# A change to a kernel

A Trainium2 kernel in raw Bass. Each change is traced through the code before it is run; then its result is given, and at the end why.

## The inputs

From the reference program:

~~~python
D_MODEL = 1024
BATCH = 1
SEQ = 1024
DEPTH = 1
N_META = 16
EPS = 1e-6
MLA_HEADS = 8
Q_LORA_RANK = 384
KV_LORA_RANK = 256
QK_NOPE_DIM = 128
QK_ROPE_DIM = 64
V_HEAD_DIM = 128
MLA_WIDTH = MLA_HEADS * V_HEAD_DIM
ROPE_THETA = 10000.0
Q_BLOCK = 128
HGRN_KEY_DIM = 128
HGRN_HEADS = D_MODEL // HGRN_KEY_DIM
HGRN_VAL_DIM = D_MODEL // HGRN_HEADS
HGRN_K_WIDTH = HGRN_HEADS * HGRN_KEY_DIM
HGRN_V_WIDTH = HGRN_HEADS * HGRN_VAL_DIM
CHUNK = 64
SUB_CHUNK = 16
N_SUB = CHUNK // SUB_CHUNK
HGRN_PAD = CHUNK - N_META
D_FF = -(-8 * D_MODEL // (3 * 256)) * 256
IN_SIZES = [Q_LORA_RANK, KV_LORA_RANK, QK_ROPE_DIM,
            HGRN_K_WIDTH, HGRN_K_WIDTH, HGRN_K_WIDTH, HGRN_V_WIDTH, HGRN_V_WIDTH,
            D_MODEL, D_MODEL]
IN_WIDTH = int(sum(IN_SIZES))
IN_SPLIT = [int(v) for v in np.cumsum(IN_SIZES)[:-1]]
kernel_name = "hybrid_mla_hgrn2_gated_encoder"
_drawn_inputs = setup_inputs
def setup_inputs(seed: int = 0) -> dict:
    key = jax.random.key(seed)
    ks = jax.random.split(key, 20)
    f32 = jnp.float32
    nrm = lambda k, shape, fan_in: jax.random.normal(k, shape, f32) * fan_in ** -0.5
    gain = lambda k, shape: 1.0 + 0.02 * jax.random.normal(k, shape, f32)
    return {
        "x": jax.random.normal(ks[0], (BATCH, SEQ, D_MODEL), f32),
        "meta_tokens": jax.random.normal(ks[1], (N_META, D_MODEL), f32),
        "g_mix_pre": gain(ks[2], (DEPTH, D_MODEL)),
        "w_in": nrm(ks[3], (DEPTH, D_MODEL, IN_WIDTH), D_MODEL),
        "g_cq": gain(ks[4], (DEPTH, Q_LORA_RANK)),
        "g_ckv": gain(ks[5], (DEPTH, KV_LORA_RANK)),
        "w_uq": nrm(ks[6], (DEPTH, Q_LORA_RANK, MLA_HEADS * (QK_NOPE_DIM + QK_ROPE_DIM)), Q_LORA_RANK),
        "w_ukv": nrm(ks[7], (DEPTH, KV_LORA_RANK, MLA_HEADS * (QK_NOPE_DIM + V_HEAD_DIM)), KV_LORA_RANK),
        "lb_logits": 0.1 * jax.random.normal(ks[8], (DEPTH + 1, 2, HGRN_K_WIDTH), f32),
        "g_hgrn": gain(ks[9], (DEPTH, HGRN_VAL_DIM)),
        "w_o": nrm(ks[10], (DEPTH, D_MODEL, D_MODEL), D_MODEL),
        "g_mix_post": gain(ks[11], (DEPTH, D_MODEL)),
        "g_ffn_pre": gain(ks[12], (DEPTH, D_MODEL)),
        "w_gate": nrm(ks[13], (DEPTH, D_MODEL, D_FF), D_MODEL),
        "w_up": nrm(ks[14], (DEPTH, D_MODEL, D_FF), D_MODEL),
        "w_down": nrm(ks[15], (DEPTH, D_FF, D_MODEL), D_FF),
        "g_ffn_post": gain(ks[16], (DEPTH, D_MODEL)),
    }
def setup_inputs(seed=0):
    import zlib
    import numpy as np
    out = dict(_drawn_inputs(seed))
    spreads = {}
    factors = {'meta_tokens': 2.798,
     'g_cq': 8.0,
     'g_ckv': 8.0,
     'lb_logits': 22.475,
     'g_hgrn': 25.128,
     'g_mix_post': 3.428,
     'g_ffn_pre': 3.474,
     'g_ffn_post': 17.473}
    for name, (base, spread) in spreads.items():
        noise = np.random.default_rng([zlib.crc32(name.encode()), seed]).standard_normal(out[name].shape)
        drawn = base * np.exp(spread * noise) if base else spread * noise
        out[name] = __import__('jax').numpy.asarray(drawn.astype(out[name].dtype))
    for name, factor in factors.items():
        out[name] = (out[name] * factor).astype(out[name].dtype)
    return out
~~~

## The kernel

This version passes the check below. Parts that the changes do not touch are left out, as marked.

~~~python
from contextlib import ExitStack
import numpy as np
import concourse.bass as bass
from concourse import mybir
F32 = mybir.dt.float32
F32R = mybir.dt.float32r
U32 = mybir.dt.uint32
ACT = mybir.ActivationFunctionType
ALU = mybir.AluOpType
AX = mybir.AxisListType
P = 128
D = 1024
SEQ = 1024
META = 16
L = SEQ + META
EPS = 1e-6
KT = D // P
HEADS = 8
# ... lines 19 to 22 left out
FT = D_FF // P
# ... lines 24 to 27 left out
HALF = 512
# ... lines 29 to 33 left out
class At:
    def __init__(self, base, j=None, step=1):
        self.base, self.j, self.step = base, j, step
    def count(self, per, k, lag=0):
        n = (self.base - lag) * per + k
        return n if self.j is None else self.j * (per * self.step) + n
    def index(self):
        return self.base if self.j is None else self.j * self.step + self.base
class Signal:
    def __init__(self, sem, per):
        self.sem, self.per = sem, per
    def wait(self, eng, at, k, lag=0):
        n = at.count(self.per, k, lag)
        if at.j is None and n <= 0:
            return
        assert at.j is not None or n > 0
        eng.wait_ge(self.sem, n)
# ... lines 51 to 56 left out
        self.raw, self.hi, self.lo = (sb(f"w_{n}", [P, 2 * KT * P], dt)
                                      for n, dt in (("raw", F32), ("hi", F32R), ("lo", F32R)))
        self.sem_in = [Signal(t.sem(f"w_in{i}"), 3 * 16) for i in range(2)]
        self.hi_done, self.lo_done = Signal(t.sem("w_hi_done"), 6), Signal(t.sem("w_lo_done"), 6)
# ... lines 61 to 72 left out
        def sb(name, shape, dt=F32):
            return c.enter_context(nc.sbuf_tensor(name, shape, dt))
        X = sb("X", [P, KT, L])
        square = [t.raw[:, i * L:(i + 1) * L] for i in range(2)]
        square_sum, rs = t.raw[:, 2 * L:3 * L], t.raw[:, 3 * L:4 * L]
# ... lines 78 to 86 left out
        sem = t.sem
        consts_in, lb_in = sem("consts_in"), sem("lb_in")
        x_in = [sem(f"x_in{k}") for k in range(KT)]
# ... lines 90 to 205 left out
                def weight_lo(part):
                    i = part % 2
                    pool.wait_ge(vw_hi_done, part + 1)
                    pool.tensor_tensor(vw_lo[i], vw_raw[i], vw_hi[i].bitcast(F32), ALU.subtract
                                       ).then_inc(vw_lo_done, 1)
# ... lines 211 to 251 left out
FWD, BWD = 0, 1
# ... lines 253 to 256 left out
        self.after = [sum(len(x) for x in chunks[:s + 1]) for s in range(6)]
# ... lines 258 to 287 left out
def hgrn_heads(nc, t, hn_hi, hn_lo, weights):
    with ExitStack() as c:
        def sb(name, shape, dt=F32):
            return c.enter_context(nc.sbuf_tensor(name, shape, dt))
        w_raw, w_hi, w_lo, w_in, w_hi_done, w_lo_done = weights.of_blocks()
# ... lines 293 to 297 left out
        q, gate = sb("q", [P, SEQ]), sb("gate", [P, SEQ])
# ... lines 299 to 307 left out
        square = sb("o_square", [P, HALF])
        rs = square
        r = sb("r", [P, HALF])
        waited = sb("waited", [P, 1])
        bank = [c.enter_context(nc.psum_tensor(f"h_bank{i}", [P, HALF], F32)) for i in range(8)]
        ends_bank, in_bank, o_bank, u_bank = bank[4:8]
        def signal(name, per):
            return Signal(t.sem(name), per)
# ... lines 316 to 318 left out
        key_done, q_done, gate_done, sums_done = (signal("key_done", 2), signal("q_done", 1),
                                                  signal("gate_done", 2), signal("sums_done", 2))
# ... lines 321 to 325 left out
        o_done, o_squared, o_summed = signal("o_done", 2), signal("o_squared", 2), signal("o_summed", 2)
# ... lines 327 to 342 left out
        def place(dd, name, g=0):
# ... lines 344 to 437 left out
                def weight_hi(p, s):
                    w_in[s % 2].wait(act, p, 16 * (s // 2 + 1))
                    proj_done.wait(act, p, projections(p).after[s - 2] if s >= 2 else 0)
                    act.copy(w_hi[s % 2][:], w_raw[s % 2][:]).then_inc(w_hi_done.sem, 1)
# ... lines 442 to 604 left out
                def weight_lo(p, s):
                    w_hi_done.wait(dve, p, s + 1)
                    dve.tensor_tensor(w_lo[s % 2][:], w_raw[s % 2][:], w_hi[s % 2][:].bitcast(F32),
                                      ALU.subtract).then_inc(w_lo_done.sem, 1)
# ... lines 609 to 722 left out
def dram_head(x, i):
    return x[bass.ds(i, 1)].rearrange("a p n -> (a p) n")
# ... lines 725 to 727 left out
class Latents:
    def __init__(self, t, weights, memory, semaphores):
        def sb(name, shape, dt=F32):
# ... lines 731 to 736 stand in the diff
        self.table = sb("rope_table", [P, L])
        self.weights = (*(x[0] for x in weights.blocks()),
                        signal("aw_in", 16), signal("aw_hi_done", 1), signal("aw_lo_done", 1))
def latents(nc, t, lat):
    with ExitStack() as c:
        def sb(name, shape, dt=F32):
            return c.enter_context(nc.sbuf_tensor(name, shape, dt))
        w_raw = [sb(f"lw_raw{i}", [P, KVT, HALF]) for i in range(2)]
        w_hi = [sb(f"lw_hi{i}", [P, KVT, HALF], F32R) for i in range(2)]
        w_lo = [sb(f"lw_lo{i}", [P, KVT, HALF], F32R) for i in range(2)]
        aw_raw, aw_hi, aw_lo, aw_in, aw_hi_done, aw_lo_done = lat.weights
        TILES = [("ckv", 0), ("ckv", 1), ("cq", 0), ("cq", 1), ("cq", 2)]
# ... lines 749 to 751 left out
        square = {x: sb(f"l_square_{x[0]}{x[1]}", [P, width[x[0]]]) for x in TILES}
        rs = {n: sb(f"rs_{n}", [P, width[n]]) for n in ("ckv", "cq")}
        hi, lo = ({n: lat.parts[n, x] for n in ("ckv", "cq")} for x in ("hi", "lo"))
        turned = sb("kr_turned", [P, L])
        stage = [sb(f"mv_stage{i}", [P, HALF]) for i in range(2)]
        bank = [c.enter_context(nc.psum_tensor(f"l_bank{i}", [P, HALF], F32)) for i in range(8)]
        sum_banks = {"cq": bank[3:5], "ckv": bank[5:8]}
        sem = t.sem
        w_in, table_in = [sem(f"lw_in{i}") for i in range(2)], sem("table_in")
        w_hi_done, w_lo_done = sem("lw_hi_done"), sem("lw_lo_done")
# ... lines 762 to 770 left out
        with nc.Block() as block:
# ... lines 772 to 798 left out
                def weight_hi(b):
                    act.wait_ge(w_in[b], 16)
                    act.copy(w_hi[b][:], w_raw[b][:]).then_inc(w_hi_done, 1)
# ... lines 802 to 862 left out
            def _(pe):
# ... lines 864 to 877 left out
                for u, (half, tile) in enumerate(units):
# ... lines 879 to 883 left out
                    for k in range(KVT):
                        last = three(pe, bank[5 + u % 3][:], hi["ckv"][:, k, cols], lo["ckv"][:, k, cols],
                                     w_hi[half][:, k, :], w_lo[half][:, k, :], k == 0, k == KVT - 1)
                    last.then_inc(v_done, 1)
def attention_heads(nc, t, weights, lat, used):
# ... lines 889 to 894 stand in the diff
        table = lat.table
        w_raw, w_hi, w_lo, w_in, w_hi_done, w_lo_done = lat.weights
        q_nope = {(x, i): sb(f"q_nope_{x}{i}", [P, HALF], F32R) for x in both_parts for i in range(2)}
# ... lines 898 to 901 left out
        TILES, QS = TT + 1, HALF // P
# ... lines 903 to 910 left out
        sums, sums_tail, inv = ([sb(f"{n}{i}", [P, QS]) for i in range(2)] for n in ("sums", "sums_tail", "inv"))
        minus_scale = sb("minus_scale", [P, 1])
        RING = 3
# ... lines 914 to 920 stand in the diff
        first, second = s_bank[0][:, 0:HALF], s_bank[0][:, HALF:2 * HALF]
        PIECES = [("k", 2 * QT, KVT, ckv, a, w, out) for (a, w), out in zip(CHUNKS3, (first, second, tail_bank[:]))]
# ... lines 923 to 925 left out
        NP_ = len(PIECES)
        OF_SEGMENT = (range(5), range(5, 7))
        BY_ACT = [i for i, piece in enumerate(PIECES) if not piece[0].startswith("rope")]
        def signal(name, per):
            return Signal(t.sem(name), per)
        cleared = t.sem("attention_cleared")
        v_in, v_hi_done, v_lo_done = signal("av_in", 32), signal("av_hi_done", 1), signal("av_lo_done", 1)
        piece_done, piece_hi, piece_read = (signal("a_piece", NP_), signal("a_piece_hi", len(BY_ACT)),
                                            signal("a_read", NP_))
# ... lines 935 to 937 left out
        exp_done, sum_done, inv_done, p_done = (signal(n, 2 * QS) for n in ("exp_done", "sum_done", "inv_done",
                                                                            "p_done"))
# ... lines 940 to 946 stand in the diff
            with eng.Fori(0, HEADS // 2 - 1) as j:
                both(At(2, j, 2), At(1, j, 2))
# ... lines 949 to 954 left out
        with nc.Block() as block:
            @block.sync
            def _(sp):
                for s in used:
                    sp.sem_clear(s)
                def both(p, h):
# ... lines 961 to 969 left out
                    if h is not None:
                        hh = h.index()
                        for i in range(2):
# ... lines 973 to 975 left out
                            sp.dma_start(rec[i][:], dram_head(t.d_r, hh)[:, cols]).then_inc(gate_in[i].sem, 16)
                    if p is not None:
                        w_hi_done.wait(sp, p, 1)
# ... lines 979 to 991 stand in the diff
# ... lines 992 to 1004 left out
                    pool.tensor_tensor(v["lo", par][:], v_raw, v["hi", par][:].bitcast(F32), ALU.subtract
                                       ).then_inc(v_lo_done.sem, 1)
                def both(p, h):
                    for which, (cur, nxt) in enumerate(segments(p, h)):
                        if p is not None:
                            if which == 0:
                                values(p)
                            else:
                                weights(p, 2)
                        if cur is not None:
# ... lines 1015 to 1021 stand in the diff
            def _(act):
                def weights(at, k):
# ... lines 1024 to 1032 left out
                        act.copy(k_nope["hi", par][:, a:a + w], src[:, 0:w]).then_inc(piece_hi.sem, 1)
# ... lines 1034 to 1037 left out
                    act.copy(q_nope["hi", half][:], src).then_inc(piece_hi.sem, 1)
                def fold_high(p, half):
                    fold_done.wait(act, p, half + 1)
                    act.copy(q_rope["hi", half][:], o_bank[:]).then_inc(fold_hi.sem, 1)
# ... lines 1042 to 1045 left out
                    act.copy(v["hi", par][:], v_raw).then_inc(v_hi_done.sem, 1)
# ... lines 1047 to 1056 left out
                def high(cur, k):
                    h, i = cur
                    e = i * TILES + k
                    turn_done.wait(act, h, e + 1)
# ... lines 1061 to 1067 stand in the diff
                                piece(p, i)
# ... lines 1069 to 1073 left out
                    for j in range(QS):
# ... lines 1075 to 1080 left out
                        if j == 1 and p is not None:
                            if which == 0:
# ... lines 1083 to 1088 stand in the diff
                iterations(act, both)
            @block.vector
            def _(dve):
# ... lines 1092 to 1097 left out
                        dve.tensor_tensor(k_nope["lo", par][:, a:a + w], src[:, 0:w],
                                          k_nope["hi", par][:, a:a + w].bitcast(F32),
                                          ALU.subtract).then_inc(piece_read.sem, 1)
# ... lines 1101 to 1103 left out
                        dve.tensor_tensor(q_nope["lo", half][:], src, q_nope["hi", half][:].bitcast(F32),
                                          ALU.subtract).then_inc(piece_read.sem, 1)
# ... lines 1106 to 1112 left out
                    dve.tensor_tensor(q_rope["lo", half][0:ROPE, :], o_bank[0:ROPE, :],
                                      q_rope["hi", half][0:ROPE, :].bitcast(F32), ALU.subtract
                                      ).then_inc(fold_lo.sem, 1)
# ... lines 1116 to 1144 left out
                def low(cur, k):
                    h, i = cur
                    p_hi.wait(dve, h, i * TILES + k + 1)
# ... lines 1148 to 1154 stand in the diff
                    if cur is not None:
# ... lines 1156 to 1159 left out
                    for j in range(QS):
# ... lines 1161 to 1164 left out
                        if nxt is not None:
                            find_shift(nxt, j)
# ... lines 1167 to 1178 stand in the diff
                        segment(cur, nxt, p, which)
                iterations(dve, both)
            @block.tensor
            def _(pe):
# ... lines 1183 to 1250 left out
                def multiply(cur, k, p=None):
                    h, i = cur
                    par = h.base % 2
                    if k == 0:
                        v_lo_done.wait(pe, h, 1)
                        gated.wait(pe, h, i)
                        if p is not None:
                            fold_lo.wait(pe, p, i + 1)
                    p_lo.wait(pe, h, i * TILES + k + 1)
                    three(pe, o_bank[:], v["hi", par][:, k, :], v["lo", par][:, k, :],
                          turned_hi[k % RING][:], turned_lo[k % RING][:], k == 0,
                          k == TILES - 1).then_inc(pv_done.sem, 1)
                def segment(cur, nxt, p, which):
# ... lines 1264 to 1283 left out
                    if cur is not None:
                        multiply(cur, TILES - 1)
                def both(p, h):
# ... lines 1287 to 1293 stand in the diff
        def shared(*tensors):
            with ExitStack() as place:
# ... lines 1296 to 1321 stand in the diff
        y_sum, h_sum = silu, sq_sum
        out_sum_bank, h_sum_bank = bank[2], bank[3]
        sem = t.sem
        w_in = [sem(f"fw_in{i}") for i in range(2)]
# ... lines 1326 to 1332 stand in the diff
        o_scaled, h_done, h_squared, h_added, h_summed, h_rs = (
            sem(n) for n in ("out_scaled", "h_done", "h_squared", "h_added", "h_summed", "h_rs"))
        n_done, n_hi, n_lo, h_out, h_zeroed = sem("n_done"), sem("n_hi"), sem("n_lo"), sem("h_out"), sem("h_zeroed")
        def signal(name, per):
            return Signal(sem(name), per)
        gate_done, up_done, sig_done, silu_done, prod_done, hid_hi, hid_lo = (
            signal(n, 1) for n in ("ffn_gate_done", "ffn_up_done", "ffn_sig_done", "ffn_silu_done",
                                   "ffn_prod_done", "hidden_hi_done", "hidden_lo_done"))
# ... lines 1341 to 1382 left out
        with nc.Block() as block:
            @block.sync
            def _(sp):
# ... lines 1386 to 1406 left out
                def load_out(b):
                    if b > 2:
                        sp.wait_ge(w_hi_done, b - 2)
                        sp.wait_ge(w_lo_done, b - 2)
                    sp.dma_start(w_raw[b % 2][:], t.d["w_out"][b % KT]).then_inc(w_in[b % 2], 16)
# ... lines 1412 to 1426 stand in the diff
                    load_out(b)
# ... lines 1428 to 1453 left out
            def _(pool):
                def add_square(e):
                    m = e % KT
                    if m == 0:
                        return
                    pool.wait_ge(o_squared, e + 1)
                    if m == 1 and e > KT:
                        pool.wait_ge(o_summed, 1)
                    if m > 1:
# ... lines 1463 to 1476 stand in the diff
            def _(act):
                def weight_hi(per, at, s, k):
                    act.wait_ge(w_in[k % 2], landed(per, at, s, k))
                    act.copy(w_hi[k % 2][:], w_raw[k % 2][:]).then_inc(w_hi_done, 1)
                def feed(s):
                    def tile(at, beside):
                        up_done.wait(act, at, 1, lag=1)
                        weight_hi(2, at, s, 1)
                        gate_done.wait(act, at, 1)
                        prod_done.wait(act, at, 1, lag=1)
                        act.activation(silu[:], gate_bank[:], ACT.Sigmoid).then_inc(sig_done.sem, 1)
                        weight_hi(2, at, s, 2)
                        beside()
                        prod_done.wait(act, at, 1)
                        act.copy(hidden["hi"][:, bass.ds(at.index() - s * FT, 1), :],
                                 prod[:].unsqueeze(1)).then_inc(hid_hi.sem, 1)
                    return tile
# ... lines 1494 to 1520 left out
                def weight_hi_out(b):
                    act.wait_ge(w_in[b % 2], 16 * ((b + 1) // 2))
                    if b >= 2:
                        act.wait_ge(o_done, b - 1)
                    act.copy(w_hi[b % 2][:], w_raw[b % 2][:]).then_inc(w_hi_done, 1)
# ... lines 1526 to 1532 left out
                def o_inverse_rms(s):
# ... lines 1534 to 1545 stand in the diff
                    act.copy(h[s][:, m, :], bank[b % 2][:]).then_inc(o_copied, 1)
                    if b >= 2:
                        before = b - 2
                        act.wait_ge(o_added, before // KT * (KT - 1) + max(before % KT, 1))
                    act.activation(square[b % 2][:], bank[b % 2][:], ACT.Square).then_inc(o_squared, 1)
                def square_h(m):
                    act.wait_ge(h_done, m + 1)
                    act.activation(h_square[0][m], h[0][:, m, :], ACT.Square).then_inc(h_squared, 1)
                def normed_hi(m):
                    act.wait_ge(n_done, m + 1)
                    act.copy(acts[0]["hi"][:, m, :], normed[m % 2]).then_inc(n_hi, 1)
                def square_h_step(i, pair):
                    act.wait_ge(h_done, pair.count(2, KT + i + 1))
                    act.wait_ge(h_added, pair.count(2, KT + i - 1))
                    src = h[1][:, bass.ds(pair.index() * 2 + i, 1), :]
                    act.activation(h_square[1][i].unsqueeze(1), src, ACT.Square).then_inc(h_squared, 1)
                def normed_hi_step(i, pair):
                    act.wait_ge(n_done, pair.count(2, KT + i + 1))
# ... lines 1564 to 1574 stand in the diff
                          4: [lambda m=m: normed_hi(m) for m in (0, 1, 2)],
                          5: [lambda m=m: normed_hi(m) for m in (3, 4, 5)],
                          6: [lambda m=m: normed_hi(m) for m in (6, 7)]}
                for b in range(OUT_BLOCKS):
                    if 2 <= b + 1 < OUT_BLOCKS:
                        weight_hi_out(b + 1)
                    elif b + 1 == OUT_BLOCKS:
                        act.wait_ge(o_done, b)
                        weight_hi(2, At(0), 0, 0)
# ... lines 1584 to 1596 stand in the diff
                act.wait_ge(out_added, KT)
# ... lines 1598 to 1601 left out
            def _(dve):
# ... lines 1603 to 1614 left out
                        dve.tensor_tensor(hidden["lo"][:, f, :], prod[:].unsqueeze(1),
                                          hidden["hi"][:, f, :].bitcast(F32), ALU.subtract
                                          ).then_inc(hid_lo.sem, 1)
# ... lines 1618 to 1623 left out
                def finish(i, pair):
# ... lines 1625 to 1628 left out
                    dve.scalar_tensor_tensor(out=y[:, m, :], in0=y[:, m, :], scalar=gain, in1=rs[:].unsqueeze(1),
                                             op0=ALU.mult, op1=ALU.mult).then_inc(f_scaled, 1)
                    dve.wait_ge(f_scaled, pair.count(2, i + 1))
# ... lines 1632 to 1642 stand in the diff
                                             ).then_inc(o_scaled, 1)
                    dve.wait_ge(o_scaled, e)
                    dve.tensor_tensor(h[s][:, m, :], h[s][:, m, :], x_res[:, m, :], ALU.add).then_inc(h_done, 1)
                def add_square(src):
                    dve.tensor_tensor(h_sum[:], h_sum[:], src, ALU.add).then_inc(h_added, 1)
# ... lines 1648 to 1651 left out
                    dve.tensor_tensor(acts[s]["lo"][:, m, :], normed[i].unsqueeze(1),
                                      acts[s]["hi"][:, m, :].bitcast(F32), ALU.subtract).then_inc(n_lo, 1)
# ... lines 1654 to 1681 left out
                def weight_lo_out(b):
# ... lines 1683 to 1695 stand in the diff
                    residual(0, slice(m, m + 1), t.gain("mix_post", m), m + 1)
# ... lines 1697 to 1707 left out
                for m in range(KT + 1):
                    if m < KT:
                        if m >= 2:
                            dve.wait_ge(n_lo, m - 1)
                        normalize(0, m % 2, slice(m, m + 1), t.gain("ffn_pre", m))
                    if m:
                        dve.wait_ge(n_hi, m)
                        normed_lo(0, (m - 1) % 2, slice(m - 1, m))
                    if m in (3, 6):
# ... lines 1717 to 1724 stand in the diff
                pairs(dve, 0, pair)
# ... lines 1726 to 1728 left out
                tiles(dve, 1, feed(1), ("one", nothing), ("one", clear_sum), ("over", finish))
# ... lines 1730 to 1732 left out
                for m in range(KT + 1):
                    if m < KT:
                        dve.scalar_tensor_tensor(out=y[:, m, :], in0=y[:, m, :], scalar=t.gain("ffn_post", m),
                                                 in1=rs[:], op0=ALU.mult, op1=ALU.mult).then_inc(f_scaled, 1)
                    if m and m - 1 not in BY_POOL:
# ... lines 1738 to 1746 stand in the diff
                def feed(s):
# ... lines 1748 to 1754 stand in the diff
                        beside()
                    return tile
# ... lines 1757 to 1776 left out
                def project(b, between=(None, None)):
                    s = b // KT
                    if b:
                        pe.wait_ge(w_lo_done, b)
# ... lines 1781 to 1788 stand in the diff
                            between[1]()
                    last.then_inc(o_done, 1)
                def add_up_o(s):
                    pe.wait_ge(o_added, (KT - 1) * (s + 1))
                    if s:
                        pe.wait_ge(o_rs, 2)
                    pe.matmul(out_sum_bank[:], t.const("ones"), y_sum[:], start=True, stop=True).then_inc(o_summed, 1)
                def add_up_h(s):
                    pe.wait_ge(h_added, KT * (s + 1))
                    if s:
                        pe.wait_ge(h_rs, 2)
                    pe.matmul(h_sum_bank[:], t.const("ones"), h_sum[:], start=True, stop=True).then_inc(h_summed, 1)
# ... lines 1801 to 1810 stand in the diff
# ... lines 1811 to 1815 left out
    def sem(self, name):
        handle = self.sems.enter_context(self.nc.semaphore(name))
        self.taken.append(handle)
        return handle
# ... lines 1820 to 1822 left out
    def const(self, name):
        i = [n for n, _ in CONSTS].index(name)
        return self.consts[:, i * P:(i + 1) * P]
# ... lines 1826 to 1844 left out
def bass_hybrid_encoder_layer(nc, d, out):
    with ExitStack() as ctx:
        early = ExitStack()
        t = Shared(nc, early)
# ... lines 1849 to 1855 stand in the diff
        t.d_r = nc.dram_tensor("hgrn_out", (HEADS, P, SEQ), F32, kind="Internal").ap()
        t.consts = ctx.enter_context(nc.sbuf_tensor("consts", [P, N_CONSTS], F32))
# ... lines 1858 to 1861 left out
        weights = Weights(t, lambda name, shape, dt: ctx.enter_context(nc.sbuf_tensor(name, shape, dt)))
        with nc.sbuf_tensor("raw", [P, 6 * L], F32) as raw:
            t.raw = raw
            with nc.sbuf_tensor("hn_hi", [P, KT, L], F32R) as hn_hi, nc.sbuf_tensor("hn_lo", [P, KT, L], F32R) as hn_lo:
                normalize_and_values(nc, t, hn_hi, hn_lo, weights)
                hgrn_heads(nc, t, hn_hi, hn_lo, weights)
            with ExitStack() as of_attention:
# ... lines 1869 to 1877 stand in the diff
    return np.asarray(w).reshape(n, P, m).transpose(1, 0, 2)
# ... lines 1879 to 1884 left out
    at = np.cumsum([0, Q_RANK, KV_RANK, ROPE] + [D] * 7)
# ... lines 1886 to 1902 left out
    tiles = lambda m, n, k: np.stack([moving_last(np.asarray(m)[:, i * P:(i + 1) * P], k, P) for i in range(n)])
# ... lines 1904 to 1913 left out
        np.full((P, 1), EPS, np.float32)], axis=1)
# ... lines 1915 to 1927 left out
~~~

## The check

Each version is built for the chip and then run in the instruction-level simulator with its race detector on. The run must end, and the outputs must be finite and agree with the reference within bounds. A version can fail by a data race, a semaphore race, a deadlock, NaN or inf, wrong values, a read of memory that it has not written, or a refusal by the build. The simulator fills memory that was never written with NaN and refuses most reads of bytes that still belong to an earlier tile. The race detector takes semaphore waits and drains, with what follows from them, as order. Queue order serves between TensorE's matmuls and transposes, except in the row-tile case below; on another engine it does not order a compute instruction's write after an earlier compute instruction's read, whatever the distance. It also counts as data races, when nothing orders them, two engines on one PSUM bank and 32-partition quadrant, reads included; two matmuls from different row tiles of one tiling mode into one bank and quadrant; and two Pool instructions in which different Q7 cores both read or both write the same 16 partitions, the cores being counted from each operand's start partition. A wait on an engine's compute instruction covers its earlier compute instructions. Most reads of SBUF or PSUM bytes last written under another tensor's name are refused, padding included.

## Change 1, to the kernel above

~~~diff
--- before.py
+++ after.py
@@ -731,6 +731,10 @@
             return memory.enter_context(t.nc.sbuf_tensor(name, shape, dt))
         def signal(name, per):
             return Signal(semaphores.enter_context(t.nc.semaphore(name)), per)
+        self.mixed_first = sb("mixed_first", [P, KT, HALF])
+        with ExitStack() as place:
+            self.mixed_parts = {x: place.enter_context(t.nc.sbuf_tensor(f"mixed_first_{x}", [P, KT, HALF], F32R))
+                                for x in ("hi", "lo")}
         self.parts = {(n, x): sb(f"{n}_{x}", [P, k, w], F32R)
                       for n, k, w in (("cq", QT, SEQ), ("ckv", KVT, LK)) for x in ("hi", "lo")}
         self.kr = sb("kr_pair", [P, L], F32R)
@@ -889,6 +893,7 @@
     with ExitStack() as c:
         def sb(name, shape, dt=F32):
             return c.enter_context(nc.sbuf_tensor(name, shape, dt))
+        mixed_second = sb("mixed_second", [P, HALF])
         both_parts = ("hi", "lo")
         cq, ckv = ({x: lat.parts[n, x] for x in both_parts} for n in ("cq", "ckv"))
         kr = lat.kr
@@ -914,7 +919,8 @@
         turned_hi = [sb(f"prob_hi{i}", [P, HALF], F32R) for i in range(RING)]
         turned_lo = [sb(f"prob_lo{i}", [P, HALF], F32R) for i in range(RING)]
         rec = [sb(f"rec{i}", [P, HALF]) for i in range(2)]
-        mixed = [sb(f"mixed{i}", [P, HALF]) for i in range(2)]
+        def mixed(h, i):
+            return mixed_second[:].unsqueeze(1) if i else lat.mixed_first[:, bass.ds(h.index(), 1), :]
         s_bank = [c.enter_context(nc.psum_tensor(f"a_scores{i}", [P, 2 * HALF], F32)) for i in range(2)]
         bank = [c.enter_context(nc.psum_tensor(f"a_bank{i}", [P, HALF], F32)) for i in range(4)]
         tail_bank, turn_bank, o_bank = bank[0], bank[1:3], bank[3]
@@ -940,7 +946,8 @@
         turn_done, p_hi, p_lo, pv_done = (signal(n, 2 * TILES) for n in ("turn_done", "p_hi", "p_lo", "pv_done"))
         gated, mix_done = signal("gated", 2), signal("mix_done", 2)
         gate_in = [signal(f"gate_in{i}", 32) for i in range(2)]
-        mixed_out = [signal(f"mixed_out{i}", 16) for i in range(2)]
+        mixed_out = signal("mixed_out", 16)
+        first_hi, first_lo = t.sem("mixed_first_hi"), t.sem("mixed_first_lo")
         def iterations(eng, both):
             both(At(0), None)
             both(At(1), At(0))
@@ -979,13 +986,9 @@
                         w_lo_done.wait(sp, p, 1)
                         sp.dma_start(w_raw[:], dram_block(t.d["w_head"], p.index() + 1)).then_inc(w_in.sem, 16)
                     if h is not None:
-                        for i in range(2):
-                            mix_done.wait(sp, h, i + 1)
-                            sp.dma_start(dram_head(t.d_mixed, hh)[:, i * HALF:(i + 1) * HALF],
-                                         mixed[i][:]).then_inc(mixed_out[i].sem, 16)
+                        mix_done.wait(sp, h, 2)
+                        sp.dma_start(dram_head(t.d_mixed, hh), mixed_second[:]).then_inc(mixed_out.sem, 16)
                 iterations(sp, both)
-                for i in range(2):
-                    sp.wait_ge(mixed_out[i].sem, 16 * HEADS)
             @block.gpsimd
             def _(pool):
                 pool.memset(minus_scale[:], -SM_SCALE).then_inc(cleared, 1)
@@ -1015,7 +1018,7 @@
                             x, i = cur
                             gated.wait(pool, x, i + 1)
                             gate_in[i].wait(pool, x, 32)
-                            pool.tensor_tensor(mixed[i][:], mixed[i][:], rec[i][:], ALU.add
+                            pool.tensor_tensor(mixed(x, i), mixed(x, i), rec[i][:].unsqueeze(1), ALU.add
                                                ).then_inc(mix_done.sem, 1)
                 iterations(pool, both)
             @block.scalar
@@ -1061,7 +1064,13 @@
                     pv_done.wait(act, h, e + 1 - RING)
                     act.copy(turned_hi[k % RING][:], turn_bank[k % 2][:]).then_inc(p_hi.sem, 1)
                 act.preload_act_table_set("natural_log_exp_and_others")
+                def split_high(k):
+                    if k == 0:
+                        piece_done.wait(act, At(HEADS - 1), NP_)
+                    mix_done.wait(act, At(k), 1)
+                    act.copy(lat.mixed_parts["hi"][:, k, :], lat.mixed_first[:, k, :]).then_inc(first_hi, 1)
                 def segment(cur, nxt, p, which):
+                    last = p is None
                     if p is not None:
                         for i in OF_SEGMENT[which]:
                             if i in BY_ACT:
@@ -1083,6 +1092,8 @@
                                 values(p)
                             else:
                                 weights(p, 2)
+                        if last:
+                            split_high(which * QS + j)
                 def both(p, h):
                     for which, (cur, nxt) in enumerate(segments(p, h)):
                         segment(cur, nxt, p, which)
@@ -1148,7 +1159,12 @@
                     dve.tensor_tensor(turned_lo[k % RING][:], turn_bank[k % 2][:],
                                       turned_hi[k % RING][:].bitcast(F32), ALU.subtract
                                       ).then_inc(p_lo.sem, 1)
+                def split_low(k):
+                    dve.wait_ge(first_hi, k + 1)
+                    dve.tensor_tensor(lat.mixed_parts["lo"][:, k, :], lat.mixed_first[:, k, :],
+                                      lat.mixed_parts["hi"][:, k, :].bitcast(F32), ALU.subtract).then_inc(first_lo, 1)
                 def segment(cur, nxt, p, which):
+                    last = p is None
                     if p is not None:
                         for i in OF_SEGMENT[which]:
                             piece(p, i)
@@ -1167,12 +1183,16 @@
                             normalize(nxt, j)
                         if cur is not None and 2 * j + 3 < TILES:
                             low(cur, 2 * j + 3)
+                        if last:
+                            split_low(which * QS + j)
                     if cur is not None:
                         h, i = cur
                         pv_done.wait(dve, h, (i + 1) * TILES)
                         gate_in[i].wait(dve, h, 32)
-                        mixed_out[i].wait(dve, h, 16, lag=1)
-                        dve.tensor_tensor(mixed[i][:], o_bank[:], gate[i][:], ALU.mult).then_inc(gated.sem, 1)
+                        if i:
+                            mixed_out.wait(dve, h, 16, lag=1)
+                        dve.tensor_tensor(mixed(h, i), o_bank[:].unsqueeze(1), gate[i][:].unsqueeze(1), ALU.mult
+                                          ).then_inc(gated.sem, 1)
                 dve.wait_ge(cleared, 4)
                 def both(p, h):
                     for which, (cur, nxt) in enumerate(segments(p, h)):
@@ -1287,7 +1307,8 @@
                     for which, (cur, nxt) in enumerate(segments(p, h)):
                         segment(cur, nxt, p, which)
                 iterations(pe, both)
-def output_and_ffn(nc, t, weights):
+    return mixed_out.sem
+def output_and_ffn(nc, t, weights, mixed_first, mixed_out):
     with ExitStack() as c:
         def sb(name, shape, dt=F32):
             return c.enter_context(nc.sbuf_tensor(name, shape, dt))
@@ -1296,26 +1317,30 @@
                 return [place.enter_context(nc.sbuf_tensor(n, shape, dt)) for n, shape, dt in tensors]
         both_parts = ("hi", "lo")
         h2_last, = shared(("h2_second", [P, KT, HALF], F32))
-        acts = [{x: sb(f"ffn_in{i}_{x}", [P, KT, HALF], F32R) for x in both_parts} for i in range(2)]
+        ffn_in = {(0, "hi"): sb("ffn_in0_hi", [P, KT, HALF], F32R)}
         w_raw, w_hi, w_lo = weights.blocks()
         square = [sb(f"f_square{i}", [P, HALF]) for i in range(2)]
-        rs = sb("f_rs", [P, HALF])
+        rs, silu = sb("f_rs", [P, HALF]), sb("silu", [P, HALF])
+        sb("of_raw", [P, 6 * L - KT * HALF - 4 * HALF])
+        y = sb("ffn_out", [P, KT, HALF])
+        for i, x in ((1, "hi"), (1, "lo"), (0, "lo")):
+            ffn_in[i, x] = sb(f"ffn_in{i}_{x}", [P, KT, HALF], F32R)
+        acts = [{x: ffn_in[i, x] for x in both_parts} for i in range(2)]
         mixed_hi2, first_squares, x_res, mixed_lo2, h_first, squares, _, normed, rs2 = shared(
             ("mixed_second_hi", [P, KT, HALF], F32R), ("h_squares", [P, FT - 2 * KT, HALF], F32),
             ("x_res", [P, KT, HALF], F32), ("mixed_second_lo", [P, KT, HALF], F32R),
             ("h_first", [P, KT, HALF], F32), ("h_squares_ring", [P, 2, HALF], F32),
             ("unused", [P, FT - 2 * KT - 5, HALF], F32), ("normed", [P, 2, HALF], F32), ("f_rs2", [P, HALF], F32))
         hidden = {x: sb(f"hidden_{x}", [P, FT, HALF], F32R) for x in both_parts}
-        y = sb("ffn_out", [P, KT, HALF])
-        silu, prod, sq_sum = sb("silu", [P, HALF]), sb("prod", [P, HALF]), sb("square_sum", [P, HALF])
+        prod, sq_sum = sb("prod", [P, HALF]), sb("square_sum", [P, HALF])
         h2 = square
         bank = [c.enter_context(nc.psum_tensor(f"f_bank{i}", [P, HALF], F32)) for i in range(8)]
         gate_bank, up_bank, y_bank, sum_bank = bank[4], bank[5], bank[6:8], bank[2]
-        mixed = [acts[1], {"hi": mixed_hi2, "lo": mixed_lo2}]
+        mixed = [mixed_first, {"hi": mixed_hi2, "lo": mixed_lo2}]
         h = [h_first[:], y[:]]
         x_res, rs2 = x_res[:], rs2[:]
-        mixed_raw = [y[:], x_res]
-        MIXED_LOADS = [(0, 0, 2), (0, 2, 2), (0, 4, 4), (1, 0, 4), (1, 4, 4)]
+        mixed_raw = x_res
+        MP_ = KT // 2
         ring = [squares[:, i, :] for i in range(2)]
         h_square = {0: [first_squares[:, m, :] for m in range(FT - 2 * KT)] + ring, 1: ring}
         normed = [normed[:, i, :] for i in range(2)]
@@ -1326,7 +1351,7 @@
         w_hi_done, w_lo_done = sem("fw_hi_done"), sem("fw_lo_done")
         OUT_BLOCKS = 2 * KT
         FFN_BLOCKS = 2 * FT + 3 * KT
-        m_in = [sem(f"m_in{i}") for i in range(len(MIXED_LOADS))]
+        m_in = [sem(f"m_in{i}") for i in range(2)]
         x_in, m_hi, m_lo = sem("xres_in"), sem("m_hi"), sem("m_lo")
         o_done, o_copied, o_squared, o_added, o_summed, o_rs = (
             sem(f"out_{n}") for n in ("done", "copied", "squared", "added", "summed", "rs"))
@@ -1412,15 +1437,17 @@
                 def store_h(s):
                     sp.wait_ge(h_done, KT * (s + 1))
                     sp.dma_start(t.d_h2[:, :, s * HALF:(s + 1) * HALF], h[s]).then_inc(h_out, 16)
-                for i, (half, first, n) in enumerate(MIXED_LOADS):
-                    src = t.d_mixed[first:first + n, :, half * HALF:(half + 1) * HALF].rearrange("k p n -> p k n")
-                    sp.dma_start(mixed_raw[half][:, first:first + n, :], src).then_inc(m_in[i], 16)
-                    if i < 2:
-                        load_out(i + 1)
-                sp.wait_ge(m_hi, 2 * KT)
-                sp.wait_ge(m_lo, 2 * KT)
-                sp.dma_start(x_res, t.d["x"][:, :, 0:HALF]).then_inc(x_in, 16)
-                for b in range(3, OUT_BLOCKS):
+                load_out(1)
+                load_out(2)
+                sp.wait_ge(mixed_out, 16 * HEADS)
+                for i in range(2):
+                    src = t.d_mixed[i * MP_:(i + 1) * MP_].rearrange("k p n -> p k n")
+                    sp.dma_start(mixed_raw[:, i * MP_:(i + 1) * MP_, :], src).then_inc(m_in[i], 16)
+                    load_out(i + 3)
+                for b in range(5, OUT_BLOCKS):
+                    if b == 6:
+                        sp.wait_ge(m_lo, KT)
+                        sp.dma_start(x_res, t.d["x"][:, :, 0:HALF]).then_inc(x_in, 16)
                     if b == OUT_BLOCKS - 2:
                         store_h(0)
                         sp.dma_start(x_res, t.d["x"][:, :, HALF:SEQ]).then_inc(x_in, 16)
@@ -1463,14 +1490,19 @@
                         pool.wait_ge(o_added, e // KT * (KT - 1) + m - 1)
                     pool.tensor_tensor(y_sum[:], (square[(e - 1) % 2] if m == 1 else y_sum)[:], square[e % 2][:],
                                        ALU.add).then_inc(o_added, 1)
-                for e in range(OUT_BLOCKS):
+                def weight_lo(count, i):
+                    pool.wait_ge(w_hi_done, count)
+                    pool.tensor_tensor(w_lo[i][:], w_raw[i][:], w_hi[i][:].bitcast(F32),
+                                       ALU.subtract).then_inc(w_lo_done, 1)
+                for e in range(OUT_BLOCKS - 1):
                     add_square(e)
                 pool.wait_ge(w_lo_done, OUT_BLOCKS - 1)
-                with pool.Fori(0, FFN_BLOCKS) as j:
+                weight_lo(OUT_BLOCKS, 0)
+                add_square(OUT_BLOCKS - 1)
+                weight_lo(OUT_BLOCKS + 1, 1)
+                with pool.Fori(0, FFN_BLOCKS - 1) as j:
                     for i in range(2):
-                        pool.wait_ge(w_hi_done, 2 * j + (OUT_BLOCKS + i))
-                        pool.tensor_tensor(w_lo[i][:], w_raw[i][:], w_hi[i][:].bitcast(F32),
-                                           ALU.subtract).then_inc(w_lo_done, 1)
+                        weight_lo(2 * j + (OUT_BLOCKS + 2 + i), i)
                 for m in BY_POOL:
                     add_last(pool, "pool", m)
             @block.scalar
@@ -1534,12 +1566,9 @@
                     inverse_rms_of(rs[:], out_sum_bank, o_summed, o_scaled, o_rs, s)
                 def h_inverse_rms(s):
                     inverse_rms_of(rs2, h_sum_bank, h_summed, n_done, h_rs, s)
-                def mixed_hi(q):
-                    half, k = q // KT, q % KT
-                    for i, (of_half, first, n) in enumerate(MIXED_LOADS):
-                        if of_half == half and first <= k < first + n:
-                            act.wait_ge(m_in[i], 16)
-                    act.copy(mixed[half]["hi"][:, k, :], mixed_raw[half][:, k, :]).then_inc(m_hi, 1)
+                def mixed_hi(k):
+                    act.wait_ge(m_in[k // MP_], 16)
+                    act.copy(mixed_hi2[:, k, :], mixed_raw[:, k, :]).then_inc(m_hi, 1)
                 def projected(b):
                     s, m = b // KT, b % KT
                     act.wait_ge(o_done, b + 1)
@@ -1564,11 +1593,7 @@
                     act.copy(acts[1]["hi"][:, bass.ds(pair.index() * 2 + i, 1), :], normed[i].unsqueeze(1)
                              ).then_inc(n_hi, 1)
                 act.preload_act_table_set("natural_log_exp_and_others")
-                for q in range(3):
-                    mixed_hi(q)
                 weight_hi_out(1)
-                for q in range(3, 2 * KT):
-                    mixed_hi(q)
                 beside = {0: [lambda m=m: square_h(m) for m in (0, 1)],
                           1: [lambda m=m: square_h(m) for m in (2, 3, 4, 5)],
                           2: [lambda m=m: square_h(m) for m in (6, 7)], 3: [lambda: h_inverse_rms(0)],
@@ -1584,13 +1609,16 @@
                     if b == KT:
                         o_inverse_rms(0)
                     projected(b)
+                    if b in (2, 4):
+                        for k in range(MP_):
+                            mixed_hi((b - 2) // 2 * MP_ + k)
                     if b >= KT:
                         for step in beside.get(b - KT, []):
                             step()
                 act.wait_ge(h_out, 16)
                 act.wait_ge(o_done, OUT_BLOCKS)
-                tiles(act, 0, feed(0), ("one", lambda: o_inverse_rms(1)), ("over", square_h_step), ("one", nothing),
-                      ("one", lambda: h_inverse_rms(1)), ("over", normed_hi_step))
+                tiles(act, 0, feed(0), ("one", nothing), ("one", lambda: o_inverse_rms(1)), ("over", square_h_step),
+                      ("one", nothing), ("one", lambda: h_inverse_rms(1)), ("over", normed_hi_step))
                 act.wait_ge(h_out, 32)
                 pairs(act, 0, down(0))
                 tiles(act, 1, feed(1), ("one", nothing), ("one", lambda: inverse_rms(0)))
@@ -1632,11 +1660,10 @@
                     dve.wait_ge(h2_in[i], pair.count(16, 16))
                     dve.tensor_tensor(y[:, m, :], y[:, m, :], h2[i][:].unsqueeze(1), ALU.add
                                       ).then_inc(out_added, 1)
-                def mixed_lo(q):
-                    dve.wait_ge(m_hi, q + 1)
-                    dve.tensor_tensor(mixed[q // KT]["lo"][:, q % KT, :], mixed_raw[q // KT][:, q % KT, :],
-                                      mixed[q // KT]["hi"][:, q % KT, :].bitcast(F32), ALU.subtract
-                                      ).then_inc(m_lo, 1)
+                def mixed_lo(k):
+                    dve.wait_ge(m_hi, k + 1)
+                    dve.tensor_tensor(mixed_lo2[:, k, :], mixed_raw[:, k, :], mixed_hi2[:, k, :].bitcast(F32),
+                                      ALU.subtract).then_inc(m_lo, 1)
                 def residual(s, m, gain, e):
                     dve.scalar_tensor_tensor(out=h[s][:, m, :], in0=h[s][:, m, :], scalar=gain,
                                              in1=rs[:].unsqueeze(1), op0=ALU.mult, op1=ALU.mult
@@ -1683,13 +1710,13 @@
                     dve.wait_ge(w_hi_done, b)
                     dve.tensor_tensor(w_lo[b % 2][:], w_raw[b % 2][:], w_hi[b % 2][:].bitcast(F32),
                                       ALU.subtract).then_inc(w_lo_done, 1)
-                for q in range(2 * KT):
-                    mixed_lo(q)
-                    if q == 2:
-                        weight_lo_out(1)
+                weight_lo_out(1)
                 clear_h_sum(0)
                 for b in range(2, KT + 2):
                     weight_lo_out(b)
+                    if b in (3, 5):
+                        for k in range(MP_):
+                            mixed_lo((b - 3) // 2 * MP_ + k)
                 dve.wait_ge(o_rs, 2)
                 dve.wait_ge(x_in, 16)
                 for m in range(KT):
@@ -1717,8 +1744,8 @@
                         weight_lo_out(KT + 6 + (m == 6))
                 clear_h_sum(1)
                 dve.wait_ge(h_out, 16)
-                tiles(dve, 0, feed(0), ("one", nothing), ("over", residual_step), ("one", last_square),
-                      ("one", nothing), ("over", normalize_step))
+                tiles(dve, 0, feed(0), ("one", nothing), ("one", nothing), ("over", residual_step),
+                      ("one", last_square), ("one", nothing), ("over", normalize_step))
                 dve.wait_ge(h_summed, 2)
                 dve.memset(sq_sum[:], 0.0).then_inc(zeroed, 1)
                 dve.wait_ge(zeroed, 1)
@@ -1738,9 +1765,11 @@
                         add_last(dve, "dve", m - 1)
             @block.tensor
             def _(pe):
-                def multiply(out, slot, x, tile, first, last):
+                def multiply(out, slot, x, tile, first, last, by_lo=False):
                     n = len(tile)
                     for k in range(n):
+                        if by_lo:
+                            pe.wait_ge(n_lo, k + 1)
                         ins = three(pe, out[:], w_hi[slot][:, k, :], w_lo[slot][:, k, :], x["hi"][:, tile[k], :],
                                     x["lo"][:, tile[k], :], first and k == 0, last and k == n - 1)
                     return ins
@@ -1748,7 +1777,8 @@
                     def tile(at, beside):
                         pe.wait_ge(w_lo_done, up_to(2, at, s, 0))
                         silu_done.wait(pe, at, 1, lag=1)
-                        multiply(gate_bank, 0, acts[s], range(KT), True, True).then_inc(gate_done.sem, 1)
+                        multiply(gate_bank, 0, acts[s], range(KT), True, True,
+                                 at.j is None and at.base == 0).then_inc(gate_done.sem, 1)
                         pe.wait_ge(w_lo_done, up_to(2, at, s, 1))
                         prod_done.wait(pe, at, 1, lag=1)
                         multiply(up_bank, 1, acts[s], range(KT), True, True).then_inc(up_done.sem, 1)
@@ -1781,8 +1811,8 @@
                     if b >= 2:
                         pe.wait_ge(o_squared, b - 1)
                     for k in range(KT):
-                        if b % KT == 0:
-                            pe.wait_ge(m_lo, s * KT + k + 1)
+                        if b == KT:
+                            pe.wait_ge(m_lo, k + 1)
                         last = three(pe, bank[b % 2][:], w_hi[b % 2][:, k, :], w_lo[b % 2][:, k, :],
                                      mixed[s]["hi"][:, k, :], mixed[s]["lo"][:, k, :], k == 0, k == KT - 1)
                         if k == between[0]:
@@ -1801,10 +1831,9 @@
                 for m in range(KT):
                     project(m)
                 for m in range(KT):
-                    project(KT + m, {0: (4, lambda: add_up_o(0)), 4: (0, lambda: add_up_h(0))}.get(m, (None, None)))
-                pe.wait_ge(n_lo, KT)
-                add_up_o(1)
-                tiles(pe, 0, feed(0), *[("one", nothing)] * (KT + 1), ("one", lambda: add_up_h(1)))
+                    project(KT + m, {0: (4, lambda: add_up_o(0)), 5: (1, lambda: add_up_h(0))}.get(m, (None, None)))
+                tiles(pe, 0, feed(0), ("one", lambda: add_up_o(1)), *[("one", nothing)] * (KT + 1),
+                      ("one", lambda: add_up_h(1)))
                 pairs(pe, 0, down(0))
                 pe.wait_ge(n_lo, 2 * KT)
                 tiles(pe, 1, feed(1), ("one", lambda: add_up(0)))
@@ -1849,7 +1878,7 @@
         t.d = d
         t.d_v = nc.dram_tensor("values", (P, TT + 1, D), F32, kind="Internal").ap()
         t.d_mv = nc.dram_tensor("attention_values", (P, TT + 1, D), F32, kind="Internal").ap()
-        t.d_mixed = nc.dram_tensor("mixed", (HEADS, P, SEQ), F32, kind="Internal").ap()
+        t.d_mixed = nc.dram_tensor("mixed", (HEADS, P, HALF), F32, kind="Internal").ap()
         t.d_h2 = nc.dram_tensor("h2", (P, KT, SEQ), F32, kind="Internal").ap()
         t.out = out
         t.d_ga = nc.dram_tensor("gate_out", (HEADS, P, SEQ), F32, kind="Internal").ap()
@@ -1869,9 +1898,9 @@
                 lat = Latents(t, weights, of_attention, ctx)
                 latents(nc, t, lat)
                 used, t.sems = list(t.taken), ctx
-                attention_heads(nc, t, weights, lat, used)
+                mixed_out = attention_heads(nc, t, weights, lat, used)
         early.close()
-        output_and_ffn(nc, t, weights)
+        output_and_ffn(nc, t, weights, lat.mixed_parts, mixed_out)
 def columns(v, n):
     return np.asarray(v).reshape(n, P).T
 def moving_last(w, n, m):
~~~

### Trace

1. Hunks in order.
   - `Latents`: new `mixed_first` (16384 bytes a partition), and `mixed_parts` hi/lo in a closed `ExitStack`, so they lie under `parts`.
   - Attention: `mixed_second`; `mixed(h, i)`; one `mixed_out` signal; `first_hi`, `first_lo`.
   - Sync stores only the second half and drops its final wait. Pool and DVE use `mixed(h, i)`. ACT and DVE get `split_high`/`split_low` in the last `both`.
   - Output: new SBUF order with `of_raw`; `mixed[0]` is the passed-in parts; `mixed_raw = x_res`; two `m_in`.
   - Sync load order changes. Pool peels FFN weight blocks 16 and 17 and puts 16 before `add_square(15)`.
   - ACT and DVE: `mixed_hi`/`mixed_lo` move among the output blocks, and the step lists of `tiles` move by one.
   - PE: `by_lo` waits; `m_lo` only at `b == KT`; `add_up_h(0)` moves to block 5; `add_up_o(1)` moves from before `tiles` into it.
   - `d_mixed` shrinks to HALF, and the call passes the new arguments.

2. Does `mixed_parts` overwrite latents that are still needed? It covers 32768 bytes from the start of `parts`: cq hi and lo take 2·12288, and the other 8192 fall in ckv hi. The PE pieces read those. `split_high(0)` has `piece_done.wait(act, At(HEADS - 1), NP_)`, which is all pieces of all eight heads. DVE follows through `first_hi`. Ordered.

3. Does `split_high(k)` read finished data? `mix_done.wait(act, At(k), 1)` is 2k+1, the first half of head k from Pool. k=0 needs 1, k=4 needs 9, k=7 needs 15. The value 15 comes from `gated` at the end of DVE's first segment of head 7, while k=7 is step 3 of the second segment. `segments` is left out, but `gated.wait(pool, x, i + 1)` fits this. No cycle appears in the printed lines.

4. Second half: `mixed_out.wait(dve, h, 16, lag=1)` gives 0 (skipped) at head 0, 16 at head 1 and 112 at head 7. Sync waits `mix_done` 2(h+1) and then stores. The first half has its own slot per head, so dropping its wait loses nothing.

5. Do the parts survive the new output layout? `ffn_in0_hi` 16384, squares 4096, `f_rs` 2048, `silu` 2048 and `of_raw` (6240−4096−2048=96 floats) 384 add up to 24960, the size of `raw`. `y` then falls on `mixed_first`, and `ffn_in1_hi`/`ffn_in1_lo` fall exactly on the two parts. The PE reads them under their own names, and `acts[1]` is written later, as it was when it held `mixed[0]`. The output phase grows by 384 bytes. The full totals cannot be formed, since `N_CONSTS` and other allocations are left out.

6. The last store may still be in flight at the start of the output phase. `mixed_second` follows `mixed_first`, the latents, kr and the table, which places it just inside the span of `mixed_second_hi`. ACT writes there only after `m_in`, issued after `sp.wait_ge(mixed_out, 16 * HEADS)`. The DRAM read has the same guard.

7. Weight and mixed loads: `load_out(3)` needs hi and lo ≥ 1, `load_out(4)` needs 2, `load_out(5)` needs 3. Before `load_out(6)` comes `m_lo` ≥ 8. ACT does `mixed_hi` 0–3 after block 2 and 4–7 after block 4. DVE does `mixed_lo` after weight blocks 3 and 5. ACT's weight 6 comes at b=5, after `mixed_hi` 7, so there is no cycle. The x load into `x_res` is behind all reads of `mixed_raw`, since DVE's `m_lo` includes ACT's `m_hi`.

8. Pool: blocks 16 and 17, then `2*j + 18 + i` over 67 trips, cover 136 blocks as before. For block 16, slot 0 was last read by project(14). ACT's `act.wait_ge(o_done, b)` at b=15 precedes hi 16, so Pool's write is safe. `add_square(15)` now comes after lo 16 is released.

9. `add_up_o(1)` reads `y_sum`. Who else touches those bytes? The context line `y_sum, h_sum = silu, sq_sum` makes `y_sum` the `silu` tensor. The PE's new order is: gate matmuls of tile 0, `gate_done`, up matmuls, `beside()` = `add_up_o(1)`. ACT's tile 0 runs `gate_done.wait(act, at, 1)` and then `act.activation(silu[:], gate_bank[:], ACT.Sigmoid)`. Its other waits at base 0 ahead of that sigmoid are `up_done` lag 1 and `prod_done` lag 1, both count 0 and skipped, plus the `w_in` wait of `weight_hi`. None follows `add_up_o(1)`.

10. Could `gate_done` carry the order as it did before? Formerly `add_up_o(1)` was issued ahead of `tiles`, so a wait on the first gate product covered it. Now the gate product precedes it, and the signal says nothing about the sum. `o_inverse_rms(1)`, which waits for `o_summed`, sits in ACT's second tile, after the first sigmoid.

11. The Pool side has the same hole. Gate matmuls of tile 0 need `w_lo_done` 16, released before `add_square(15)`, and `n_lo` 1..8. That instruction reads and writes `y_sum` after `o_squared` 16. ACT's sigmoid does not wait for `o_added` 14, so Pool's read and write is also unordered with it. The PE's up product waits for lo 17, after `add_square(15)`, but that orders the PE and not ACT.

12. Remaining places, briefly. `by_lo` waits n_lo 1..8 in the first tile, which replaces the removed `n_lo` ≥ KT. `add_up_h(0)` at block 5 waits for `h_added` 8, which DVE and ACT reach from their steps beside blocks 8–10.

13. Weighing. The overlay of `mixed_parts` and the in-flight store are closed by `piece_done` and `mixed_out`. The space totals stay unknown. The shared `silu`/`y_sum` bytes have ACT's sigmoid write unordered against the PE read in `add_up_o(1)` and against Pool's last `add_square`. The order is missing on every schedule, so the race detector should report it; the values would probably be wrong too, behind that. Forecast: a data race.

Verdict before the run: it fails with a data race (chance of passing: 5 in 100).

### Result

The version deadlocked.

~~~text
DeadlockException: Deadlock detected!
simulate(): machine quiescent with 19 timeline(s) still parked — deadlock:
  core 0 I-10747: parked on SemWait { wait: SyncWait { sync_type: semaphore, id: 230, ant_name: Some("fw_lo_done"), wait_mode: sem_ge_imm, wait_value: Some(13), wait_reg: None }, receive_overhead_ns: 12 }
  core 0 I-8565: parked on SemWait { wait: SyncWait { sync_type: semaphore, id: 229, ant_name: Some("fw_hi_done"), wait_mode: sem_ge_imm, wait_value: Some(13), wait_reg: None }, receive_overhead_ns: 0 }
  core 0 I-8823: parked on SemWait { wait: SyncWait { sync_type: semaphore, id: 238, ant_name: Some("out_squared"), wait_mode: sem_ge_imm, wait_value: Some(13), wait_reg: None }, receive_overhead_ns: 8 }
  core 0 I-8986: parked on SemWait { wait: SyncWait { sync_type: semaphore, id: 246, ant_name: Some("h_summed"), wait_mode: sem_ge_imm, wait_value: Some(1), wait_reg: None }, receive_overhead_ns: 8 }
  core 0 I-9758: parked on SemWait { wait: SyncWait { sync_type: semaphore, id: 229, ant_name: Some("fw_hi_done"), wait_mode: sem_ge_imm, wait_value: Some(13), wait_reg: None }, receive_overhead_ns: 7 }
[cut]
~~~

## Trying a fix

The five printed waits (the list is cut) fit one cycle. ACT at b = 11, in `beside` step 3, waits in `h_inverse_rms(0)` for `h_summed` 1. The change moved `add_up_h(0)` from block 12 to inside `project(13)`, which first waits for `fw_lo_done` 13. DVE's `weight_lo_out(13)` and sync's `load_out(15)` need `fw_hi_done` 13, which ACT issues at b = 12; Pool's `add_square(12)` needs `out_squared` 13, also from b = 12. The sum must be issued by block 12, whose weights ACT splits before that wait, so its old place serves and ACT's list stays. Behind it stands the race of steps 9 to 11: the first sigmoid overwrites `y_sum`. ACT must wait there for `o_summed` 2, after splitting block 17.

~~~diff
--- before.py
+++ after.py
@@ -1517,4 +1517,6 @@
                         gate_done.wait(act, at, 1)
                         prod_done.wait(act, at, 1, lag=1)
+                        if at.j is None and at.base == 0:
+                            act.wait_ge(o_summed, 2)
                         act.activation(silu[:], gate_bank[:], ACT.Sigmoid).then_inc(sig_done.sem, 1)
                         weight_hi(2, at, s, 2)
@@ -1832,5 +1834,5 @@
                     project(m)
                 for m in range(KT):
-                    project(KT + m, {0: (4, lambda: add_up_o(0)), 5: (1, lambda: add_up_h(0))}.get(m, (None, None)))
+                    project(KT + m, {0: (4, lambda: add_up_o(0)), 4: (0, lambda: add_up_h(0))}.get(m, (None, None)))
                 tiles(pe, 0, feed(0), ("one", lambda: add_up_o(1)), *[("one", nothing)] * (KT + 1),
                       ("one", lambda: add_up_h(1)))
~~~

`project(12)` needs only `fw_lo_done` 12 and `out_squared` 11, both reachable before ACT's wait at b = 11, as in the passing kernel. The new wait cannot close a cycle: ACT has already split block 17, Pool's last `add_square` needs ACT's finished squares and, ahead of it, `w_lo_done` 15 and `w_hi_done` 16, all reachable before that wait, and the PE's sum follows the up product. It covers Pool too, through `o_added` 14. The left-out lines of `tiles`, and memory reuse in the new layout, remain the risk. Chance of passing: 83 in 100.

The patched version passed the check.

The run confirms that the two edits together pass; neither was tested alone, so the race is not proven by a run, and a chip ran neither version. They cure the deadlock and add order that the shared bytes need. Tile 0's sigmoid is now ordered after the up product.

"The five printed waits … fit one cycle" is false: ACT, PE and DVE form it; sync and Pool only stall behind it. "The sum must be issued by block 12" is too strong: `h_inverse_rms(0)` in entry 4 would also break the cycle. `project(12)` "needs only" two counts omits `h_added` 8.

## Why change 1 failed

The rule comes from the code: each engine's stream runs in order, so a deadlock follows when two or more streams wait in a circle, each for a count that the next issues only later. What protected these lines before was the sum's place: when ACT stopped for the sum, it had already issued its part of everything that block 12 waits for, what DVE needs from it for that block included. A chip would hang too, since the debugging page of the Trainium skill lists an unsatisfiable set of waits as a cause.

The trace in hindsight. Step 12 stopped short: "`add_up_h(0)` at block 5 waits for `h_added` 8, which DVE and ACT reach" is true, but it checks only the wait inside the sum. The step never asked what `project(13)` needs before k=1, nor who consumes `h_summed`, though `3: [lambda: h_inverse_rms(0)]`, `weight_hi_out(b + 1)` and `pe.wait_ge(w_lo_done, b)` are all printed.

Step 13 therefore ranked the faults wrongly: the run stops before the first FFN tile.

The race of steps 9 to 11 agrees with the printed lines: the sigmoid's write to `silu` has no visible wait on `add_up_o(1)` or on Pool's last `add_square`. Neither run shows it: the first never reaches that code, so the forecast of a data race was wrong, and the patched version already has the wait. The space and count figures in steps 2, 5, 7 and 8 hold.

To carry over. When a sum or signal is moved to a later place in one engine's stream, list every wait that now stands ahead of it, and check that the engine consuming the signal issues all that those waits need from it, directly or through other engines, before it stops for the signal.
